# A change to a kernel

A Trainium2 kernel in Tile for eight cores. Each change is traced through the code before it is run; then its result is given, and at the end why.

## The inputs

From the reference program:

~~~python
D_MODEL = 1024
BATCH = 1
SEQ = 1024
DEPTH = 1
N_MIXERS = 2
N_HGRN = (DEPTH + N_MIXERS - 1) // N_MIXERS
N_CONV = DEPTH // N_MIXERS
HGRN_EXPAND = 128
HGRN_HEADS = D_MODEL // HGRN_EXPAND
HGRN_DK = HGRN_EXPAND
HGRN_FDIM = HGRN_HEADS * HGRN_DK
HGRN_DV = D_MODEL // HGRN_HEADS
HGRN_CHUNK = 64
CONV_WIDTH = 31
FFN_CONV_WIDTH = 3
D_FF = 2816
N_MOD = 6
EPS = 1e-6
kernel_name = "hybrid_hgrn2_conformer_convffn_adaln"
_drawn_inputs = setup_float32
def setup_float32(seed: int = 0) -> dict:
    key = jax.random.key(0)
    ks = jax.random.split(key, 24)
    D, F = D_MODEL, D_FF
    nrm = lambda k, shape, s: jax.random.normal(k, shape, jnp.float32) * s
    return {
        "x": nrm(ks[0], (BATCH, SEQ, D), 1.0),
        "c": nrm(ks[1], (BATCH, D), 1.0),
        "ada_w": nrm(ks[2], (DEPTH, D, N_MOD * D), 0.5 * D ** -0.5),
        "ada_b": nrm(ks[3], (DEPTH, N_MOD * D), 0.02),
        "pre_mix_g": 1.0 + nrm(ks[4], (DEPTH, D), 0.02),
        "post_mix_g": 1.0 + nrm(ks[5], (DEPTH, D), 0.02),
        "pre_ffn_g": 1.0 + nrm(ks[6], (DEPTH, D), 0.02),
        "post_ffn_g": 1.0 + nrm(ks[7], (DEPTH, D), 0.02),
        "hgrn_w_in": nrm(ks[8], (N_HGRN, D, 2 * HGRN_FDIM + 2 * D), D ** -0.5),
        "hgrn_lb_logits": nrm(ks[9], (DEPTH + 1, HGRN_FDIM), 1.0),
        "hgrn_gnorm_g": 1.0 + nrm(ks[10], (N_HGRN, HGRN_DV), 0.02),
        "hgrn_w_out": nrm(ks[11], (N_HGRN, D, D), D ** -0.5),
        "conv_w_in": nrm(ks[12], (N_CONV, D, 2 * D), D ** -0.5),
        "conv_b_in": nrm(ks[13], (N_CONV, 2 * D), 0.02),
        "conv_dw_w": nrm(ks[14], (N_CONV, CONV_WIDTH, D), CONV_WIDTH ** -0.5),
        "conv_dw_b": nrm(ks[15], (N_CONV, D), 0.02),
        "conv_ln_g": 1.0 + nrm(ks[16], (N_CONV, D), 0.02),
        "conv_ln_b": nrm(ks[17], (N_CONV, D), 0.02),
        "conv_w_out": nrm(ks[18], (N_CONV, D, D), D ** -0.5),
        "conv_b_out": nrm(ks[19], (N_CONV, D), 0.02),
        "ffn_w_up": nrm(ks[20], (DEPTH, D, 2 * F), D ** -0.5),
        "ffn_dw_w": nrm(ks[21], (DEPTH, FFN_CONV_WIDTH, 2 * F), FFN_CONV_WIDTH ** -0.5),
        "ffn_dw_b": nrm(ks[22], (DEPTH, 2 * F), 0.02),
        "ffn_w_down": nrm(ks[23], (DEPTH, F, D), F ** -0.5),
    }
def setup_float32(seed=0):
    import zlib
    import numpy as np
    out = dict(_drawn_inputs(seed))
    spreads = {}
    factors = {'pre_mix_g': 7.453,
     'post_mix_g': 8.0,
     'pre_ffn_g': 20.739,
     'post_ffn_g': 34.09,
     'hgrn_gnorm_g': 8.0,
     'ffn_dw_b': 21.505}
    for name, (base, spread) in spreads.items():
        noise = np.random.default_rng([zlib.crc32(name.encode()), seed]).standard_normal(out[name].shape)
        drawn = base * np.exp(spread * noise) if base else spread * noise
        out[name] = __import__('jax').numpy.asarray(drawn.astype(out[name].dtype))
    for name, factor in factors.items():
        out[name] = (out[name] * factor).astype(out[name].dtype)
    return out
def setup_inputs():
    return {k: jnp.asarray(v).astype(jnp.bfloat16) for k, v in setup_float32(0).items()}
~~~

## The kernel

This version passes the check below.

~~~python
from concourse import mybir
import concourse.bass as bass
from concourse.libnrt import PhysicalAddress, get_dma_mask_from_physical
from concourse.replica_groups import logical_to_physical_core_id
dt = mybir.dt
BF, F32 = dt.bfloat16, dt.float32
ACT = mybir.ActivationFunctionType
ALU = mybir.AluOpType
EPS = 1e-6
GROUP = [list(range(8))]
def input_shard_spec():
    return {}
def bc(ap, axis, n):
    ap = ap.unsqueeze(axis)
    shape = list(ap.shape)
    shape[axis] = n
    return ap.to_broadcast(shape)
def kernel(tc, ins, outs):
    nc = tc.nc
    v, s, g, t, sp = nc.vector, nc.scalar, nc.gpsimd, nc.tensor, nc.sync
    x = ins["x"][0]
    ada = ins["ada_w"][0]
    w_in = ins["hgrn_w_in"][0]
    wu_d = ins["ffn_w_up"][0]
    wd_d = ins["ffn_w_down"][0]
    out = outs[0][0]
    act = s.activation
    pid = sp.partition_id()
    pid_v = v.partition_id()
    pid_s = s.partition_id()
    P = tc.sbuf_pool(name="P", bufs=1)
    p = P.__enter__()
    PS = tc.psum_pool(name="PS", bufs=1)
    ps = PS.__enter__()
    M = tc.sbuf_pool(name="M", bufs=1)
    m = M.__enter__()
    def pst(shape, dty, name, tag):
        return ps.tile(shape, dty, name=name, tag=tag, bufs={"pj": 3, "kv": 2}.get(tag, 1))
    def dep(inst, prev, cls):
        tc.add_manual_dep(inst.ins, prev.ins.name, mybir.DependencyInfo(cls, mybir.DependencyReason.DATA), reason="order")
        return inst
    def after(inst, prev):
        return dep(inst, prev, mybir.DependencyClass.NoSync)
    dma_chain = []
    def wload(dst, src, gate=None, depth=2):
        d = sp.dma_start(out=dst, in_=src)
        if gate is not None:
            dep(d, gate, mybir.DependencyClass.Sync)
        elif len(dma_chain) >= depth:
            dep(d, dma_chain[-depth], mybir.DependencyClass.Sync)
        if dma_chain:
            after(d, dma_chain[-1])
        dma_chain.append(d)
    NLE = "natural_log_exp_and_others"
    tab0 = s.preload_act_table_set(NLE)
    xr = m.tile([128, 1024], BF, name="xr")
    xh = m.tile([32, 1024], BF, name="xh")
    xn = m.tile([128, 1024], BF, name="xn")
    xnT = [m.tile([128, 8, 64], BF, name=f"xnT{i}") for i in range(2)]
    for h in range(2):
        sp.dma_start(out=xr[h * 64 : (h + 1) * 64, :], in_=x[bass.ds(pid * 64 + h * 512, 64), :])
    crow = p.tile([1, 128], BF, name="crow")
    sp.dma_start(out=crow[:], in_=ins["c"][0][bass.ds(pid * 128, 128)].unsqueeze(0))
    adaA = m.tile([128, 2048], BF, name="adaA")
    sp.dma_start(out=adaA[:], in_=ada[bass.ds(pid * 128, 128), 0:2048])
    adaB = m.tile([128, 4096], BF, name="adaB")
    w4 = [m.tile([128, 8, 128], BF, name=f"w4_{n}") for n in range(4)]
    def w4src(n):
        return w_in[:, bass.ds(pid * 128 + n * 1024, 128)].rearrange("(k p) c -> p k c", p=128)
    rowA = p.tile([112, 128], BF, name="rowA")
    rowB = p.tile([88, 128], BF, name="rowB")
    rowC = p.tile([59, 128], BF, name="rowC")
    dww = ins["ffn_dw_w"][0]
    def rows(dst, lo, src, eng):
        n = src.shape[0] // 128
        eng.dma_start(out=dst[lo : lo + n, :], in_=src.rearrange("(k p) -> k p", p=128))
    sp.dma_start(out=rowC[57:59, :], in_=ins["hgrn_lb_logits"][:, bass.ds(pid * 128, 128)])
    sp.dma_start(out=w4[1][:], in_=w4src(1))
    ident = p.tile([128, 128], BF, name="ident")
    v.memset(ident[:], 1.0)
    g.affine_select(out=ident[:], in_=ident[:], pattern=[[-1, 128]], compare_op=ALU.is_equal, fill=0.0, base=0, channel_multiplier=1)
    rows(rowC, 0, ins["ada_b"][0], g)
    rows(rowC, 48, ins["pre_mix_g"][0], g)
    rows(rowC, 56, ins["hgrn_gnorm_g"][0], g)
    g.dma_start(out=xh[:], in_=x.rearrange("(b t) d -> b t d", t=64)[:, 62:64, :])
    rows(rowA, 0, ins["post_mix_g"][0], g)
    rows(rowA, 8, ins["pre_ffn_g"][0], g)
    rows(rowA, 16, ins["post_ffn_g"][0], g)
    rows(rowA, 24, ins["ffn_dw_b"][0], g)
    rows(rowA, 68, dww[2], g)
    rows(rowB, 0, dww[0], g)
    rows(rowB, 44, dww[1], g)
    hT = [m.tile([128, 8, 8, 64], BF, name=f"hT{i}") for i in range(2)]
    def tl(name, dty=BF, shape=(128, 512)):
        return m.tile(list(shape), dty, name=name, bufs=2)
    epst = p.tile([128, 1], F32, name="epst")
    v.memset(epst[:], EPS)
    one1 = p.tile([1, 1], BF, name="one1")
    v.memset(one1[:], 1.0)
    ones = p.tile([128, 128], BF, name="ones")
    v.memset(ones[:], 1.0)
    mhalf = p.tile([128, 4], F32, name="mhalf")
    v.memset(mhalf[:], -0.5)
    hmask = p.tile([128, 16], BF, name="hmask")
    v.memset(hmask[:], 1.0)
    v.memset(hmask[:, 0:2], 0.0)
    MS = tc.manual_schedule(engines={mybir.EngineType.PE})
    MS.__enter__()
    cps = pst([128, 1], F32, "cps", "tp")
    t.matmul(cps[:], crow[:], one1[:], start=True, stop=True)
    cT = p.tile([128, 2], F32, name="cT")
    v.tensor_copy(cT[:, 0:1], cps[:])
    v.tensor_scalar(cT[:, 1:2], cps[:], -80.0, None, ALU.max)
    ce = p.tile([128, 1], F32, name="ce")
    after(act(ce[:], cT[:, 1:2], ACT.Exp, scale=-1.0), tab0)
    v.tensor_scalar(ce[:], ce[:], 1.0, None, ALU.add)
    v.reciprocal(ce[:], ce[:])
    cond = p.tile([128, 1], BF, name="cond")
    v.tensor_mul(cond[:], cT[:, 0:1], ce[:])
    def matvec(adat, nj, name, tag="tp", prev=None):
        mp = pst([128, nj], F32, name + "ps", tag)
        for j in range(nj):
            a = t.matmul(mp[:, j : j + 1], adat[:, j * 128 : (j + 1) * 128], cond[:], start=True, stop=True)
            if prev is not None and j == 0:
                after(a, prev)
        mine = p.tile([128, nj], F32, name=name)
        v.tensor_copy(mine[:], mp[:])
        return mine, p.tile([128, 8, nj], F32, name=name + "e")
    ssx = m.tile([128, 3], F32, name="ssx")
    jx = xn
    after(act(jx[:, 0:512], xr[:, 0:512], ACT.Square, accum_out=ssx[:, 0:1]), tab0)
    v.scalar_tensor_tensor(jx[:, 512:1024], xr[:, 512:1024], 1.0, xr[:, 512:1024], ALU.mult, ALU.mult, accum_out=ssx[:, 1:2])
    v.tensor_add(ssx[:, 2:3], ssx[:, 0:1], ssx[:, 1:2])
    act(ssx[:, 2:3], ssx[:, 2:3], ACT.Ln, bias=epst[:], scale=1.0 / 1024)
    act(ssx[:, 2:3], ssx[:, 2:3], ACT.Exp, scale=-0.5)
    v.tensor_scalar(xn[:], xr[:], ssx[:, 2:3], None, ALU.mult)
    xnp = [pst([128, 4, 128], BF, "xnp", "pj") for _ in range(2)]
    for k in range(4):
        t.transpose(xnp[0][:, k, :], xn[:, k * 128 : (k + 1) * 128], ident[:])
    m1, m1e = matvec(adaA, 16, "mod1")
    for k in range(4, 8):
        t.transpose(xnp[1][:, k - 4, :], xn[:, k * 128 : (k + 1) * 128], ident[:])
    v.tensor_copy(xnT[0][:, 0:4, :], xnp[0][:, :, 0:64])
    s.copy(xnT[0][:, 4:8, :], xnp[1][:, :, 0:64])
    v.tensor_copy(xnT[1][:, 0:4, :], xnp[0][:, :, 64:128])
    xnT1 = s.copy(xnT[1][:, 4:8, :], xnp[1][:, :, 64:128])
    def modsum(every, nj, off, name):
        mod = p.tile([128, nj], F32, name=name + "s")
        v.tensor_reduce(mod[:], every[:].rearrange("p r j -> p j r"), mybir.AxisListType.X, ALU.add)
        v.tensor_add(mod[:], mod[:], pC[:, off : off + nj])
        return mod
    def bcast(cc, dst, srct, sem):
        return cc.remote_dma_broadcast_einops(dst, srct, remote_sem=sem, repeat="R p f -> S p R f")
    hTf = [hT[i][:].rearrange("p r k t -> p r (k t)") for i in range(2)]
    with tc.collective(replica_groups=GROUP, shared_outs=[m1e[:], hT[0][:], hT[1][:]], sems=3, stream="ag") as cc:
        n0 = bcast(cc, m1e[:], m1[:], cc.sems[0])
        n1 = bcast(cc, hTf[0], xnT[0][:].rearrange("p k t -> p (k t)"), cc.sems[1])
        n2 = bcast(cc, hTf[1], xnT[1][:].rearrange("p k t -> p (k t)"), cc.sems[2])
        cc.wait_inc(cc.sems[0], n0, acquire=[m1e[:]])
        cc.wait_inc(cc.sems[1], n1, acquire=[hT[0][:]])
        cc.wait_inc(cc.sems[2], n2, acquire=[hT[1][:]])
    pC = p.tile([128, 59], F32, name="pC")
    tpc = pst([128, 59], BF, "tpc", "tp")
    t.transpose(tpc[:], rowC[:], ident[0:59, 0:59])
    v.tensor_copy(pC[:], tpc[:])
    xT = [p.tile([128, 8, 66], BF, name=f"xT{h}") for h in range(2)]
    xp = pst([128, 8, 128], BF, "xp", "op")
    for k in range(8):
        (t.transpose(xp[:, k, :], xr[:, k * 128 : (k + 1) * 128], ident[:]))
    for h in range(2):
        s.copy(xT[h][:, :, 2:66], xp[:, :, h * 64 : (h + 1) * 64])
    def warmup(n, tag="op"):
        warm = pst([128, 512], F32, "warm", tag)
        for i in range(n):
            t.matmul(warm[:], ones[:], warm_rhs[0], start=True, stop=True)
    warm_rhs = [xr[:, 0:512]]
    mod1 = modsum(m1e, 16, 0, "mod1")
    G1 = p.tile([128, 8], F32, name="G1")
    v.scalar_tensor_tensor(G1[:], mod1[:, 8:16], 1.0, pC[:, 48:56], ALU.add, ALU.mult)
    sh1 = p.tile([128, 8], BF, name="sh1")
    v.tensor_copy(sh1[:], mod1[:, 0:8])
    pbias = [p.tile([128, 1], F32, name=f"pbias{n}") for n in range(4)]
    def prep_br(n):
        br = pst([128, 1], F32, "br", ("tp", "tp", "ao", "kv")[n])
        for k in range(8):
            t.matmul(br[:], w4[n][:, k, :], sh1[:, k : k + 1], start=(k == 0), stop=(k == 7))
        T["br", n] = br
    def prep_w(n):
        if n != 1:
            return g.tensor_mul(w4[n][:], w4[n][:], bc(G1[:], 2, 128))
        for k in range(8):
            last = v.tensor_scalar(w4[n][:, k, :], w4[n][:, k, :], G1[:, k : k + 1], None, ALU.mult)
        return last
    def prep_pb(n):
        v.tensor_copy(pbias[n][:], T["br", n][:])
    T = {}
    warmup(1, "ao")
    prep_br(1)
    warmup(2, "ao")
    gate = prep_w(1)
    prep_pb(1)
    wload(w4[2][:], w4src(2), gate=xnT1)
    wload(w4[0][:], w4src(0))
    wload(w4[3][:], w4src(3))
    wload(adaB[:], ada[bass.ds(pid * 128, 128), 2048:6144])
    wo = p.tile([128, 8, 1024], BF, name="wo", tag="wo")
    for k in range(0, 8, 2):
        wload(wo[:, k : k + 2, :], ins["hgrn_w_out"][0, k * 128 : (k + 2) * 128, :].rearrange("(k p) c -> p k c", p=128))
    wu0 = p.tile([128, 8, 2, 1408], BF, name="wu0")
    CG = [(0, 256), (256, 512), (512, 768), (768, 1024), (1024, 1408)]
    def load_wu(w, base):
        for lo, hi in CG:
            for ab in range(2):
                c0_ = ab * 2816 + base
                wload(w[:, :, ab, lo:hi], wu_d[:, c0_ + lo : c0_ + hi].rearrange("(k p) c -> p k c", p=128))
    wu0_pieces = [(ab, lo, hi) for lo, hi in CG for ab in range(2)]
    def wu0_load(n0, n1, gate=None):
        for i, (ab, lo, hi) in enumerate(wu0_pieces[n0:n1]):
            wload(
                wu0[:, :, ab, lo:hi],
                wu_d[:, ab * 2816 + lo : ab * 2816 + hi].rearrange("(k p) c -> p k c", p=128),
                gate=gate if i == 0 else None,
            )
    wu0_load(0, 3)
    amask = m.tile([128, 128], BF, name="amask")
    smask = m.tile([128, 512], BF, name="smask")
    atm = [m.tile([128, 4, 128], BF, name=f"atm{h}") for h in range(2)]
    kis = [[m.tile([128, 8, 64], BF, name=f"ki{h}_{i}") for i in range(1, 4)] for h in range(2)]
    send = [m.tile([128, 8, 66], BF, name=f"send{h}") for h in range(2)]
    sel = p.tile([16, 8, 128], BF, name="sel")
    Brow = p.tile([128, 1024], F32, name="Brow")
    g.memset(amask[:], 1.0)
    g.affine_select(out=amask[:], in_=amask[:], pattern=[[1, 128]], compare_op=ALU.is_ge, fill=0.0, base=0, channel_multiplier=-1)
    g.affine_select(out=amask[:, 64:128], in_=amask[:, 64:128], pattern=[[0, 64]], compare_op=ALU.is_ge, fill=0.0, base=-64, channel_multiplier=1)
    g.memset(smask[:], 1.0)
    g.memset(smask[:].rearrange("p (c l) -> p c l", l=64)[:, :, 0:1], 0.0)
    for h in range(2):
        g.memset(atm[h][:], 0.0)
        for i in range(2):
            g.memset(kis[h][i][:], 0.0)
    g.memset(send[0][:, 0, 0:2], 0.0)
    g.memset(sel[:], 1.0)
    g.affine_select(out=sel[:], in_=sel[:], pattern=[[-2, 8], [0, 128]], compare_op=ALU.is_ge, fill=0.0, base=0, channel_multiplier=1)
    g.affine_select(out=sel[:], in_=sel[:], pattern=[[2, 8], [0, 128]], compare_op=ALU.is_ge, fill=0.0, base=1, channel_multiplier=-1)
    lb = p.tile([128, 4], F32, name="lb")
    after(v.tensor_sub(lb[:, 0:1], pC[:, 58:59], pC[:, 57:58]), gate)
    v.tensor_scalar(lb[:, 0:1], lb[:, 0:1], 80.0, None, ALU.min)
    lastexp = act(lb[:, 0:1], lb[:, 0:1], ACT.Exp)
    v.tensor_scalar(lb[:, 0:1], lb[:, 0:1], 1.0, None, ALU.add)
    v.reciprocal(lb[:, 0:1], lb[:, 0:1])
    v.tensor_scalar(lb[:, 0:1], lb[:, 0:1], 4.54e-5, None, ALU.max)
    v.tensor_scalar(lb[:, 1:2], lb[:, 0:1], -1.0, 1.0, ALU.mult, ALU.add)
    v.memset(lb[:, 2:3], 1.0)
    lbc, omlb, onef = lb[:, 0:1], lb[:, 1:2], lb[:, 2:3]
    gn = p.tile([128, 1], F32, name="gn")
    v.tensor_copy(gn[:], pC[:, 56:57])
    vt = m.tile([128, 8, 128], BF, name="vt")
    S32 = []
    S16 = [m.tile([128, 4, 128], BF, name=f"S16_{i}", bufs=1) for i in range(4)]
    def proj_k(pp, n, h, k0):
        for k in range(k0, k0 + 4):
            t.matmul(pp[:], w4[n][:, k, :], hT[h][:, :, k, :], start=(k == 0), stop=(k == 7))
    def proj(n, h):
        pp = pst([128, 512], F32, "pj", "pj")
        proj_k(pp, n, h, 0)
        proj_k(pp, n, h, 4)
        return pp
    def vproj(h):
        pv = proj(2, h)
        vT = tl("qe")
        s.copy(vT[:], pv[:])
        return vT
    def vtrans(h, vT):
        vp = pst([128, 4, 128], BF, "vp", "tp")
        for b in range(4):
            t.transpose(vp[:, b, :], vT[:, b * 128 : (b + 1) * 128], ident[:])
        v.tensor_copy(vt[:, 4 * h : 4 * h + 4, :], vp[:])
    pf = [pst([128, 512], F32, "pj", "pj") for h in range(2)]
    xhp = pst([128, 8, 32], BF, "xhp", "op")
    for k in range(8):
        (t.transpose(xhp[:, k, :], xh[:, k * 128 : (k + 1) * 128], ident[0:32, 0:32]))
    xhs = p.tile([128, 8, 34], BF, name="xhs")
    v.memset(xhs[:, :, 0:2], 0.0)
    after(v.tensor_copy(xhs[:, :, 2:34], xhp[:]), gate)
    for h in range(2):
        (v.tensor_copy(xT[h][:, :, 0:2], xhs[:, :, bass.ds(pid_v * 2 + 16 * h, 2)]))
    hm = p.tile([128, 2], BF, name="hm")
    v.tensor_copy(hm[:], hmask[:, bass.ds(pid_v * 2, 2)])
    pA = p.tile([128, 112], F32, name="pA")
    pB = p.tile([128, 88], F32, name="pB")
    for src, dst, n in ((rowA, pA, 112), (rowB, pB, 88)):
        tp = pst([128, 112], BF, "rps", "kv")
        (t.transpose(tp[:, 0:n], src[:], ident[0:n, 0:n]))
        after(v.tensor_copy(dst[:], tp[:, 0:n]), gate)
    warmup(4, "ao")
    for h in range(2):
        proj_k(pf[h], 1, h, 0)
        proj_k(pf[h], 1, h, 4)
    offs = {1: 0, 2: 2, 3: 5}
    oR = [p.tile([128, 8, 66], BF, name=f"oR{h}") for h in range(2)]
    S32 = []
    def clamp(h):
        T["z", h] = tl("th", F32)
        v.tensor_scalar(T["z", h][:], pf[h][:], pbias[1][:], -80.0, ALU.add, ALU.max)
        act(T["z", h][:], T["z", h][:], ACT.Exp, scale=-1.0)
    def lnab(h):
        T["lb", h] = m.tile([128, 512], F32, name="lB", bufs=1)
        act(T["lb", h][:], T["z", h][:], ACT.Ln, bias=onef)
        if h:
            return
        T["lf", h] = tl("lf", F32)
        act(T["lf", h][:], T["z", h][:], ACT.Ln, scale=lbc, bias=onef)
    def rbf(h):
        T["rb", h] = m.tile([128, 512], F32, name="rb", bufs=1)
        act(T["rb", h][:], T["lb", h][:], ACT.Exp, scale=-1.0)
    def lfsub(h):
        v.tensor_sub(T["lf", h][:], T["lf", h][:], T["lb", h][:])
    def lnf(h):
        T["lf", h] = tl("lf", F32)
        act(T["lf", h][:], T["kk", h][:], ACT.Ln, scale=-1.0, bias=onef)
    def kk(h):
        T["kk", h] = m.tile([128, 512], F32, name=f"kk{h}", bufs=1) if h else m.tile([128, 512], BF, name=f"kk{h}", bufs=1)
        v.scalar_tensor_tensor(T["kk", h][:], T["z", h][:], omlb, T["rb", h][:], ALU.mult, ALU.mult)
    def scan(h):
        T["b", h] = m.tile([128, 512], F32, name="bcum", bufs=3)
        v.tensor_tensor_scan(T["b", h][:], smask[:], T["lf", h][:], 0.0, ALU.mult, ALU.add)
    def esub(h):
        b16 = T["b", h][:].rearrange("p (c l) -> p c l", l=16)
        T["e", h] = tl("lf", F32)
        v.tensor_sub(T["e", h][:].rearrange("p (c l) -> p c l", l=16), b16, bc(b16[:, :, 7], 2, 16))
    def xfac(h):
        b4 = T["b", h][:].rearrange("p (c j l) -> p c j l", j=4, l=16)
        r = b4[:, :, :, 7]
        X = tl("X", F32, (128, 8, 18))
        for i in (1, 2, 3):
            v.tensor_sub(X[:, :, offs[i] : offs[i] + i + 1], bc(r[:, :, i], 2, i + 1), r[:, :, 0 : i + 1])
        v.tensor_copy(X[:, :, 9:13], r)
        v.tensor_sub(X[:, :, 13:17], bc(b4[:, :, 3, 15], 2, 4), r)
        v.tensor_copy(X[:, :, 17], b4[:, :, 3, 15])
        T["X", h] = X
    def exps(h):
        T["ke", h], T["E", h], T["qe", h] = tl("ke"), tl("E", F32, (128, 8, 18)), tl("qe")
        act(T["ke", h][:], T["e", h][:], ACT.Exp, scale=-1.0)
        act(T["E", h][:], T["X", h][:], ACT.Exp)
        act(T["qe", h][:], T["e", h][:], ACT.Exp)
    def silu(src, name, h):
        T[name, h] = tl(name)
        act(T[name, h][:], src[:], ACT.Silu, bias=pbias[0 if name == "qs" else 3][:])
    def v4(ap):
        return ap.rearrange("p (c j l) -> p c j l", j=4, l=16)
    def ktm(h):
        T["kt", h] = tl("kt")
        v.tensor_mul(T["kt", h][:], T["kk", h][:], T["ke", h][:])
    def kendm(h):
        T["kend", h] = tl("kend")
        v.tensor_mul(v4(T["kend", h][:]), v4(T["kt", h][:]), bc(T["E", h][:, :, 13:17], 3, 16))
    def qtm(h):
        T["qt", h] = tl("qt")
        v.tensor_mul(T["qt", h][:], T["qs", h][:], T["qe", h][:])
    def qim(h):
        T["qi", h] = tl("qi")
        g.tensor_mul(v4(T["qi", h][:]), v4(T["qt", h][:]), bc(T["E", h][:, :, 9:13], 3, 16))
    def kim(h, i, eng):
        eng.tensor_mul(
            kis[h][i - 1][:].rearrange("p c (j l) -> p c j l", l=16)[:, :, 0 : i + 1, :],
            v4(T["kt", h][:])[:, :, 0 : i + 1, :],
            bc(T["E", h][:, :, offs[i] : offs[i] + i + 1], 3, 16),
        )
    def vcopy(h, pv):
        T["vT", h] = tl("osq")
        act(T["vT", h][:], pv[:], ACT.Identity, bias=pbias[2][:])
    def vtr(h):
        vp = pst([128, 4, 128], BF, "vp", "op")
        for b in range(4):
            t.transpose(vp[:, b, :], T["vT", h][:, b * 128 : (b + 1) * 128], ident[:])
        v.tensor_copy(vt[:, 4 * h : 4 * h + 4, :], vp[:])
    def kptr(h, eng=None):
        kp = pst([128, 4, 128], BF, "kp", "tp")
        for b in range(4):
            t.transpose(kp[:, b, :], T["kend", h][:, b * 128 : (b + 1) * 128], ident[:])
        T["keT", h] = tl("keT", BF, (128, 4, 128))
        (s.copy if eng is None else eng.tensor_copy)(T["keT", h][:], kp[:])
    def kvmm(h):
        T["kv", h] = []
        for half in range(2):
            kv = pst([128, 4, 128], F32, "kv", "kv")
            rows_ = slice(half * 64, half * 64 + 64)
            for b in range(4):
                t.matmul(kv[:, b, :], T["keT", h][rows_, b, :], vt[rows_, 4 * h + b, :], start=True, stop=True)
            T["kv", h].append(kv)
    def chain(h, q4):
        gi = 2 * h + q4
        S32.append(m.tile([128, 4, 128], F32, name="bcum", bufs=3))
        for c in range(4):
            cc_ = 4 * q4 + c
            kvc = T["kv", h][cc_ % 2][:, cc_ // 2, :]
            cur = S32[gi][:, c, :]
            if gi == 0 and c == 0:
                v.tensor_copy(cur, kvc)
            else:
                prev = S32[gi][:, c - 1, :] if c else S32[gi - 1][:, 3, :]
                v.scalar_tensor_tensor(cur, prev, T["E", h][:, cc_, 17:18], kvc, ALU.mult, ALU.add)
    def s16(h, q4):
        s.copy(S16[2 * h + q4][:], S32[2 * h + q4][:])
    def atmm(h):
        at = pst([128, 4, 2, 4, 16], F32, "at", "ao")
        qt5 = T["qt", h][:].rearrange("p (m c j l) -> p m c j l", c=2, j=4, l=16)
        for i in (0, 3, 2, 1):
            for b in range(4):
                lhs = T["kt", h][:, b * 128 : (b + 1) * 128] if i == 0 else kis[h][i - 1][:, 2 * b : 2 * b + 2, :].rearrange("p c l -> p (c l)")
                t.matmul(at[:, b, :, i, :], lhs, qt5[:, b, :, i, :], start=True, stop=True)
        T["at", h] = at
    def atcopy(h):
        v.copy_predicated(
            atm[h][:],
            bc(amask[:].bitcast(dt.uint16), 1, 4),
            T["at", h][:].rearrange("p m c j l -> p m (c j l)"),
        )
    def opmm(h):
        op = pst([128, 512], F32, "op", "op")
        T["op", h] = op
        for b in range(4):
            for half in range(2):
                c = 8 * h + 2 * b + half
                o_ = op[:, b * 128 + half * 64 : b * 128 + half * 64 + 64]
                t.matmul(o_, vt[:, 4 * h + b, :], atm[h][:, b, half * 64 : half * 64 + 64], start=True, stop=(c == 0))
                if c:
                    t.matmul(o_, S16[(c - 1) // 4][:, (c - 1) % 4, :], T["qi", h][:, (2 * b + half) * 64 : (2 * b + half) * 64 + 64], start=False, stop=True)
        T["osq", h] = tl("osq")
        act(T["osq", h][:], op[:], ACT.Square)
    def ogm(h):
        T["og", h] = tl("th", F32)
        v.scalar_tensor_tensor(T["og", h][:], T["op", h][:], gn[:], T["gs", h][:], ALU.mult, ALU.mult)
    def ssomm(h):
        T["sso", h] = pst([128, 4], F32, "sso", "tp")
        for b in range(4):
            t.matmul(T["sso", h][:, b : b + 1], T["osq", h][:, b * 128 : (b + 1) * 128], ones[:, 0:1], start=True, stop=True)
    def rsom(h):
        T["rsb", h] = rstd(T["sso", h], 128, 4, 1.0 / 128, "rso")
    def rsobc(h):
        T["rso", h] = pst([128, 512], F32, "rsq", "tp")
        for b in range(4):
            t.matmul(T["rso", h][:, b * 128 : (b + 1) * 128], bc(T["rsb", h][:, b], 1, 128), ident[:], start=True, stop=True)
    def sendm(h):
        v.tensor_mul(
            send[h][:, :, 2:66],
            T["og", h][:].rearrange("p (b l) -> p b l", l=64),
            T["rso", h][:].rearrange("p (b l) -> p b l", l=64),
        )
        T["sent", h] = v.tensor_copy(send[h][:, 1:8, 0:2], send[h][:, 0:7, 64:66])
        if h == 1:
            v.tensor_copy(send[1][:, 0, 0:2], send[0][:, 7, 64:66])
    def projh(n, h, part, pp=None):
        if part == 0:
            pp = pst([128, 512], F32, "pj", "pj")
        proj_k(pp, n, h, 4 * part)
        return pp
    def tab():
        s.preload_act_table_set(NLE)
    x1j = p.tile([128, 8, 2, 64], BF, name="x1j")
    h2 = [p.tile([128, 8, 66], BF, name=f"h2_{h}") for h in range(2)]
    def pt(name):
        return p.tile([128, 8, 66], BF, name=name, bufs=2)
    def colsum(sq, name):
        n = 66
        sp_ = pst([n, 1], F32, name + "p", "tp")
        for k in range(8):
            t.matmul(sp_[:], sq[:, k, :], ones[:, 0:1], start=(k == 0), stop=(k == 7))
        return rstd(sp_, n, 1, 1.0 / 1024, name)
    def rstd(sp_, n, w, scale, name):
        rs = p.tile([n, w], F32, name=name, bufs=2)
        v.tensor_scalar(rs[:], sp_[:], scale, EPS, ALU.mult, ALU.add)
        rsb = p.tile([n, w], BF, name=name + "b", bufs=2)
        g.tensor_tensor(rsb[:], rs[:], mhalf[0:n, 0:w], ALU.pow)
        return rsb
    def colbc(rsb, name):
        rp = pst([128, 66], F32, name + "q", "tp")
        t.matmul(rp[:], bc(rsb[:, 0], 1, 128), ident[0:66, 0:66], start=True, stop=True)
        return rp
    def ymm_pe(h, q, yps=None):
        yp = pst([128, 4, 66], F32, "yp", "pj")
        for i in range(4):
            mm = 4 * q + i
            for hh in range(8):
                t.matmul(yp[:, i, :], wo[:, hh, mm * 128 : (mm + 1) * 128], oR[h][:, hh, :], start=(hh == 0), stop=(hh == 7))
        if q:
            yps.append(yp)
        else:
            return pt("ysq"), pt("u"), [yp]
    def ysqm(ysq, yps, q):
        act(ysq[:, 4 * q : 4 * q + 4, :], yps[q][:], ACT.Square)
    def um(u, yps, q):
        v.tensor_mul(u[:, 4 * q : 4 * q + 4, :], yps[q][:], bc(A1[:, 4 * q : 4 * q + 4], 2, 66))
    def post_a(h, rs1, u):
        x1, xsq, xa = post_a1(h, rs1, u)
        post_a2(x1, xsq, xa)
        post_a3(x1, xa)
        return x1, xa, xsq
    def post_a1(h, rs1, u):
        x1, xsq, xa = pt("x1"), pt("xsq"), pt("ysq")
        v.tensor_mul(u[:], u[:], bc(rs1[:], 1, 8))
        v.tensor_add(x1[:], u[:], xT[h][:])
        return x1, xsq, xa
    def post_a2(x1, xsq, xa):
        act(xsq[:, 0:4, :], x1[:, 0:4, :], ACT.Square)
        v.tensor_mul(xsq[:, 4:8, :], x1[:, 4:8, :], x1[:, 4:8, :])
        v.tensor_mul(xa[:, 0:4], x1[:, 0:4], bc(A2[:, 0:4], 2, 66))
    def post_a3(x1, xa):
        g.tensor_mul(xa[:, 4:8], x1[:, 4:8], bc(A2[:, 4:8], 2, 66))
    def post_b(h, x1, xa, rs2):
        z = pt("u")
        v.tensor_mul(z[:], xa[:], bc(rs2[:], 1, 8))
        v.tensor_add(h2[h][:, 0:5, :], z[:, 0:5, :], bc(sh2[:, 0:5], 2, 66))
        g.tensor_add(h2[h][:, 5:8, :], z[:, 5:8, :], bc(sh2[:, 5:8], 2, 66))
        if h == 0:
            v.tensor_mul(h2[0][:, :, 0:2], h2[0][:, :, 0:2], bc(hm[:], 1, 8))
        g.tensor_copy(x1j[:, :, h, :], x1[:, :, 2:66])
    NS = 4
    gt = p.tile([128, 22, 2, 64], BF, name="gt")
    nup = [0]
    pend = []
    def flush():
        while pend:
            i, hs, cv = pend.pop(0)
            nh = len(hs)
            sa = p.tile([128, nh, 64], F32, name=f"sa{nh}", bufs=3)
            act(sa[:], cv[:, 0], ACT.Silu)
            g.tensor_mul(gt[:, i, hs[0] : hs[0] + nh, :], sa[:], cv[:, 1])
    def ffn_mm(i, hs):
        w, ii = (wu0, i) if i < 11 else (T["wu1"], i - 11)
        tag = ("pj", "pj", "pj", "op", "ao")[nup[0] % 5]
        nup[0] += 1
        nh = len(hs)
        up = pst([128, 2, nh, 66], F32, "up", tag)
        for ab in range(2):
            for j, h in enumerate(hs):
                for k in range(8):
                    t.matmul(up[:, ab, j, :], w[:, k, ab, ii * 128 : (ii + 1) * 128], h2[h][:, k, :], start=(k == 0), stop=(k == 7))
        return i, hs, up
    def ffn_ev(i, hs, up, mid=lambda: None):
        nh = len(hs)
        cv = p.tile([128, 2, nh, 64], F32, name=f"cv{nh}", bufs=4)
        for ab in range(2):
            ch = i + 22 * ab
            act(cv[:, ab], up[:, ab, :, 2:66], ACT.Identity, scale=pA[:, 68 + ch : 69 + ch], bias=pA[:, 24 + ch : 25 + ch])
        flush()
        for off, o in ((44, 1), (0, 0)):
            for ab in range(2):
                ch = i + 22 * ab
                if o == 0 and ab == 0:
                    mid()
                T["stt"] = v.scalar_tensor_tensor(cv[:, ab], up[:, ab, :, o : o + 64], pB[:, off + ch : off + ch + 1], cv[:, ab], ALU.mult, ALU.add)
        pend.append((i, hs, cv))
    def up_any(i, hs):
        ffn_ev(*ffn_mm(i, hs))
    def brow_t():
        hp = pst([16, 128], BF, "hp", "tp")
        t.transpose(hp[:], hl[:].rearrange("p k s -> p (k s)"), ident[:])
        return hp
    def brow(hp):
        hlT = p.tile([16, 128], BF, name="hlT")
        s.copy(hlT[:], hp[:])
        return hlT
    def brow2(hlT, hh):
        bp = pst([128, 4, 128], F32, "bp", "tp")
        for q in range(4):
            t.matmul(bp[:, q, :], sel[:, hh * 4 + q, :], hlT[:], start=True, stop=True)
        s.copy(Brow[:, hh * 512 : (hh + 1) * 512], bp[:].rearrange("p q c -> p (q c)"))
    MS2 = tc.manual_schedule(engines={mybir.EngineType.DVE, mybir.EngineType.Activation, mybir.EngineType.Pool})
    MS2.__enter__()
    clamp(0)
    lnab(0)
    rbf(0)
    clamp(1)
    lfsub(0)
    scan(0)
    lnab(1)
    prep_br(2)
    prep_w(2)
    warmup(3, "op")
    prep_br(0)
    warmup(4, "op")
    prep_w(0)
    esub(0)
    prep_pb(2)
    prep_pb(0)
    xfac(0)
    kk(0)
    v0 = projh(2, 0, 0)
    prep_br(3)
    prep_w(3)
    projh(2, 0, 1, v0)
    rbf(1)
    exps(0)
    vcopy(0, v0)
    ktm(0)
    kk(1)
    kendm(0)
    lnf(1)
    kptr(0)
    vtr(0)
    kim(0, 3, g)
    kim(0, 2, g)
    kim(0, 1, g)
    scan(1)
    kvmm(0)
    esub(1)
    q0 = proj(0, 0)
    xfac(1)
    prep_pb(3)
    chain(0, 0)
    exps(1)
    s.preload_act_table_set("silu_and_others")
    m2, m2e = matvec(adaB, 32, "mod2", "tp")
    with tc.collective(replica_groups=GROUP, shared_outs=[m2e[:]], sems=1, stream="mod2") as cc:
        n0 = bcast(cc, m2e[:], m2[:], cc.sems[0])
        cc.wait_inc(cc.sems[0], n0, acquire=[m2e[:]])
    v1 = proj(2, 1)
    silu(q0, "qs", 0)
    vcopy(1, v1)
    s16(0, 0)
    chain(0, 1)
    s16(0, 1)
    warm_rhs[0] = wo[:, 0, 0:512]
    qtm(0)
    qim(0)
    g0 = proj(3, 0)
    ktm(1)
    kendm(1)
    kptr(1)
    vtr(1)
    atmm(0)
    q1 = proj(0, 1)
    atcopy(0)
    silu(g0, "gs", 0)
    kvmm(1)
    opmm(0)
    kim(1, 3, g)
    kim(1, 2, g)
    kim(1, 1, g)
    silu(q1, "qs", 1)
    ssomm(0)
    chain(1, 0)
    rsom(0)
    ogm(0)
    g1 = proj(3, 1)
    rsobc(0)
    qtm(1)
    qim(1)
    silu(g1, "gs", 1)
    sendm(0)
    with tc.collective(replica_groups=GROUP, shared_outs=[oR[0][:]], sems=1, stream="a2a0") as cc:
        n1 = cc.remote_dma_broadcast_einops(oR[0][:], send[0][:], remote_sem=cc.sems[0], rearrange="R p S f -> S p R f")
        cc.wait_inc(cc.sems[0], n1, acquire=[oR[0][:]])
    wu0_load(3, 5, T["sent", 0])
    chain(1, 1)
    atmm(1)
    s16(1, 0)
    s16(1, 1)
    atcopy(1)
    opmm(1)
    ssomm(1)
    rsom(1)
    ogm(1)
    warmup(3, "ao")
    rsobc(1)
    sendm(1)
    with tc.collective(replica_groups=GROUP, shared_outs=[oR[1][:]], sems=1, stream="a2a1") as cc:
        n1 = cc.remote_dma_broadcast_einops(oR[1][:], send[1][:], remote_sem=cc.sems[0], rearrange="R p S f -> S p R f")
        cc.wait_inc(cc.sems[0], n1, acquire=[oR[1][:]])
    wu0_load(5, 10, T["sent", 1])
    mod2 = modsum(m2e, 32, 16, "mod2")
    A1 = p.tile([128, 8], F32, name="A1")
    v.tensor_mul(A1[:], mod2[:, 0:8], pA[:, 0:8])
    A2 = p.tile([128, 8], F32, name="A2")
    v.scalar_tensor_tensor(A2[:], mod2[:, 16:24], 1.0, pA[:, 8:16], ALU.add, ALU.mult)
    sh2 = mod2[:, 8:16]
    A3 = p.tile([128, 8], F32, name="A3")
    v.tensor_mul(A3[:], mod2[:, 24:32], pA[:, 16:24])
    hl = p.tile([128, 8, 2], BF, name="hl")
    v.tensor_copy(hl[:, :, 0], A3[:])
    v.tensor_sub(hl[:, :, 1], A3[:], hl[:, :, 0])
    warmup(4, "ao")
    ysq0, u0, yps0 = ymm_pe(0, 0)
    ysqm(ysq0, yps0, 0)
    ymm_pe(0, 1, yps0)
    um(u0, yps0, 0)
    ysqm(ysq0, yps0, 1)
    um(u0, yps0, 1)
    warmup(1, "ao")
    rs1b = colsum(ysq0, "rs1")
    warmup(1, "ao")
    ysq1, u1, yps1 = ymm_pe(1, 0)
    rs1q = colbc(rs1b, "rs1")
    x1, xsq, xa = post_a1(0, rs1q, u0)
    post_a2(x1, xsq, xa)
    ysqm(ysq1, yps1, 0)
    um(u1, yps1, 0)
    ymm_pe(1, 1, yps1)
    rs2b = colsum(xsq, "rs2")
    post_a3(x1, xa)
    ysqm(ysq1, yps1, 1)
    um(u1, yps1, 1)
    warmup(1, "kv")
    rs1b1 = colsum(ysq1, "rs1")
    rs2q = colbc(rs2b, "rs2")
    post_b(0, x1, xa, rs2q)
    warmup(2, "kv")
    rs1q = colbc(rs1b1, "rs1")
    M.__exit__(None, None, None)
    L = tc.sbuf_pool(name="L", bufs=1, reuse_waits="tile")
    l = L.__enter__()
    wu1 = T["wu1"] = l.tile([128, 8, 2, 1408], BF, name="wu1")
    wd = l.tile([128, 22, 1024], BF, name="wd")
    def load_wu1(j, gate=None):
        lo, hi = CG[j]
        for ab in range(2):
            c0_ = ab * 2816 + 1408
            wload(wu1[:, :, ab, lo:hi], wu_d[:, c0_ + lo : c0_ + hi].rearrange("(k p) c -> p k c", p=128), gate=gate if ab else None, depth=3 if j else 2)
    def load_wd(k0, k1):
        for k in range(k0, k1, 2):
            wload(wd[:, k : k + 2, :], wd_d[k * 128 : (k + 2) * 128, :].rearrange("(k p) c -> p k c", p=128), depth=3)
    every = p.tile([128, 4, 8, 256], BF, name="every", tag="wo")
    ss3 = l.tile([128, 2], F32, name="ss3")
    yb = l.tile([128, 2, 512], F32, name="yb")
    x1t = l.tile([128, 8, 128], BF, name="x1t")
    load_wu1(0)
    load_wd(0, 4)
    load_wu1(1)
    load_wd(4, 6)
    load_wu1(2)
    load_wd(6, 8)
    load_wu1(3)
    load_wd(8, 10)
    load_wu1(4)
    load_wd(10, 22)
    pa1 = post_a(1, rs1q, u1)
    m0 = ffn_mm(0, [0])
    rs2b1 = colsum(pa1[2], "rs2")
    m1 = ffn_mm(1, [0])
    ffn_ev(*m0)
    rs2q = colbc(rs2b1, "rs2")
    post_b(1, pa1[0], pa1[1], rs2q)
    m2_ = ffn_mm(2, [0])
    ffn_ev(*m1)
    ffn_ev(*m2_)
    for i in range(3, NS):
        up_any(i, [0])
    y2s = [pst([128, 512], F32, "y2", "kv") for n in range(2)]
    def down(f, n):
        t.matmul(y2s[n][:], gt[:, f].rearrange("p h t -> p (h t)"), wd[:, f, n * 512 : (n + 1) * 512], start=(f == 0), stop=(f == 21))
    order = list(range(22))
    nd = 0
    for i in range(22 - NS):
        if i < NS:
            up_any(i, [1])
        up_any(NS + i, [0, 1])
        if i == 4:
            hlT = brow(brow_t())
        if i in (6, 7):
            brow2(hlT, i - 6)
        if i == 9:
            xtp = pst([128, 8, 128], BF, "xtp", "tp")
            for q in range(8):
                t.transpose(xtp[:, q, :], x1j[:, q].rearrange("p h t -> p (h t)"), ident[:])
            s.copy(x1t[:], xtp[:])
        for _ in range(0 if i < 2 else 1):
            for n in range(2):
                down(order[nd], n)
            nd += 1
    flush()
    for n in range(2):
        for f in order[nd:]:
            down(f, n)
    for n in range(2):
        y2 = y2s[n]
        jk = l.tile([128, 512], BF, name="jk", bufs=1)
        act(jk[:], y2[:], ACT.Square, accum_out=ss3[:, n : n + 1])
        if n == 1:
            v.tensor_add(ss3[:, 0:1], ss3[:, 0:1], ss3[:, 1:2])
            v.tensor_scalar(ss3[:, 0:1], ss3[:, 0:1], 1.0 / 1024, EPS, ALU.mult, ALU.add)
            g.tensor_tensor(ss3[:, 0:1], ss3[:, 0:1], mhalf[:, 0:1], ALU.pow)
        v.tensor_mul(yb[:, n, :], y2[:], Brow[:, n * 512 : (n + 1) * 512])
    fin = l.tile([128, 4, 256], BF, name="fin")
    x1f = x1t[:].rearrange("p k c -> p (k c)")
    ybf = yb[:].rearrange("p k c -> p (k c)")
    with tc.collective(replica_groups=GROUP, shared_outs=[every[:]], sems=4, stream="fin") as cc:
        for n in range(4):
            c = slice(n * 256, (n + 1) * 256)
            v.scalar_tensor_tensor(fin[:, n, :], ybf[:, c], ss3[:, 0:1], x1f[:, c], ALU.mult, ALU.add)
        for arm in tc.SwitchCoreId([mybir.EngineType.Pool], n=128):
            rank = arm.logical % 8
            phys = [logical_to_physical_core_id(arm.logical - rank + r, arm.node_id_4) for r in range(8)]
            masks = [get_dma_mask_from_physical(phys[r], phys[0]) for r in range(8)]
            if rank:
                to = PhysicalAddress.from_phys(phys[0], node_id=arm.node_id_4)
                for n in range(4):
                    cc.remote_dma(every[:, n, rank, :], fin[:, n, :], remote_sem=cc.sems[n], pid=to.pnc, routing_id=to.rid, dma_engine_mask=masks[rank])
            else:
                cc.wait_entry_barrier(synchronizes=[every[:]])
                for n in range(4):
                    cc.wait_inc(cc.sems[n], sum(m_.bit_count() for m_ in masks[1:]), acquire=[every[:, n]])
    MS2.__exit__(None, None, None)
    MS.__exit__(None, None, None)
    for h in range(2):
        (sp if h == 0 else s).dma_start(
            cond=(pid if h == 0 else pid_s) == 0,
            out=out[h * 512 : h * 512 + 64, :].rearrange("t (n f) -> t n f", n=4),
            in_=fin[h * 64 : (h + 1) * 64],
        )
    for n in range(4):
        for h in range(2):
            (sp if h == 0 else s).dma_start(
                cond=(pid if h == 0 else pid_s) == 0,
                out=out[h * 512 + 64 : (h + 1) * 512, n * 256 : (n + 1) * 256].rearrange("(r t) f -> t r f", t=64),
                in_=every[h * 64 : (h + 1) * 64, n, 1:8],
            )
    L.__exit__(None, None, None)
    PS.__exit__(None, None, None)
    P.__exit__(None, None, None)
~~~

## The check

Each version is built for the chip and then run in the instruction-level simulator with its race detector on. The run must end, and the outputs must be finite and agree with the reference within bounds. A version can fail by a data race, a semaphore race, a deadlock, NaN or inf, wrong values, a read of memory that it has not written, or a refusal by the build. The simulator fills memory that was never written with NaN and refuses most reads of bytes that still belong to an earlier tile. Tile gives a tile its slot at its first write; tiles of one tag take their slots in the order in which the code first writes them, while other ready work may be reordered; a deadlock over slots is found when the kernel is built.

## Change 1, to the kernel above

~~~diff
--- before.py
+++ after.py
@@ -306,20 +306,15 @@
     def lnab(h):
         T["lb", h] = m.tile([128, 512], F32, name="lB", bufs=1)
         act(T["lb", h][:], T["z", h][:], ACT.Ln, bias=onef)
-        if h:
-            return
         T["lf", h] = tl("lf", F32)
         act(T["lf", h][:], T["z", h][:], ACT.Ln, scale=lbc, bias=onef)
     def rbf(h):
         T["rb", h] = m.tile([128, 512], F32, name="rb", bufs=1)
         act(T["rb", h][:], T["lb", h][:], ACT.Exp, scale=-1.0)
     def lfsub(h):
-        v.tensor_sub(T["lf", h][:], T["lf", h][:], T["lb", h][:])
-    def lnf(h):
-        T["lf", h] = tl("lf", F32)
-        act(T["lf", h][:], T["kk", h][:], ACT.Ln, scale=-1.0, bias=onef)
+        (g if h else v).tensor_sub(T["lf", h][:], T["lf", h][:], T["lb", h][:])
     def kk(h):
-        T["kk", h] = m.tile([128, 512], F32, name=f"kk{h}", bufs=1) if h else m.tile([128, 512], BF, name=f"kk{h}", bufs=1)
+        T["kk", h] = tl("kk")
         v.scalar_tensor_tensor(T["kk", h][:], T["z", h][:], omlb, T["rb", h][:], ALU.mult, ALU.mult)
     def scan(h):
         T["b", h] = m.tile([128, 512], F32, name="bcum", bufs=3)
@@ -581,6 +576,7 @@
     prep_br(0)
     warmup(4, "op")
     prep_w(0)
+    lfsub(1)
     esub(0)
     prep_pb(2)
     prep_pb(0)
@@ -590,59 +586,60 @@
     prep_br(3)
     prep_w(3)
     projh(2, 0, 1, v0)
-    rbf(1)
+    prep_pb(3)
     exps(0)
     vcopy(0, v0)
     ktm(0)
-    kk(1)
+    rbf(1)
     kendm(0)
-    lnf(1)
+    warmup(4, "op")
     kptr(0)
+    scan(1)
     vtr(0)
     kim(0, 3, g)
     kim(0, 2, g)
     kim(0, 1, g)
-    scan(1)
+    esub(1)
     kvmm(0)
-    esub(1)
     q0 = proj(0, 0)
     xfac(1)
-    prep_pb(3)
     chain(0, 0)
     exps(1)
     s.preload_act_table_set("silu_and_others")
+    chain(0, 1)
+    s16(0, 0)
+    v1 = proj(2, 1)
+    kk(1)
+    silu(q0, "qs", 0)
+    vcopy(1, v1)
+    s16(0, 1)
+    ktm(1)
+    qtm(0)
+    qim(0)
+    kendm(1)
     m2, m2e = matvec(adaB, 32, "mod2", "tp")
     with tc.collective(replica_groups=GROUP, shared_outs=[m2e[:]], sems=1, stream="mod2") as cc:
         n0 = bcast(cc, m2e[:], m2[:], cc.sems[0])
         cc.wait_inc(cc.sems[0], n0, acquire=[m2e[:]])
-    v1 = proj(2, 1)
-    silu(q0, "qs", 0)
-    vcopy(1, v1)
-    s16(0, 0)
-    chain(0, 1)
-    s16(0, 1)
-    warm_rhs[0] = wo[:, 0, 0:512]
-    qtm(0)
-    qim(0)
-    g0 = proj(3, 0)
-    ktm(1)
-    kendm(1)
+    g0 = projh(3, 0, 0)
+    atmm(0)
+    atcopy(0)
+    projh(3, 0, 1, g0)
+    silu(g0, "gs", 0)
     kptr(1)
     vtr(1)
-    atmm(0)
-    q1 = proj(0, 1)
-    atcopy(0)
-    silu(g0, "gs", 0)
-    kvmm(1)
-    opmm(0)
     kim(1, 3, g)
     kim(1, 2, g)
     kim(1, 1, g)
+    opmm(0)
+    kvmm(1)
+    warm_rhs[0] = wo[:, 0, 0:512]
+    q1 = proj(0, 1)
+    ssomm(0)
     silu(q1, "qs", 1)
-    ssomm(0)
-    chain(1, 0)
     rsom(0)
     ogm(0)
+    chain(1, 0)
     g1 = proj(3, 1)
     rsobc(0)
     qtm(1)
@@ -652,23 +649,10 @@
     with tc.collective(replica_groups=GROUP, shared_outs=[oR[0][:]], sems=1, stream="a2a0") as cc:
         n1 = cc.remote_dma_broadcast_einops(oR[0][:], send[0][:], remote_sem=cc.sems[0], rearrange="R p S f -> S p R f")
         cc.wait_inc(cc.sems[0], n1, acquire=[oR[0][:]])
-    wu0_load(3, 5, T["sent", 0])
+    wu0_load(3, 6, T["sent", 0])
     chain(1, 1)
     atmm(1)
     s16(1, 0)
-    s16(1, 1)
-    atcopy(1)
-    opmm(1)
-    ssomm(1)
-    rsom(1)
-    ogm(1)
-    warmup(3, "ao")
-    rsobc(1)
-    sendm(1)
-    with tc.collective(replica_groups=GROUP, shared_outs=[oR[1][:]], sems=1, stream="a2a1") as cc:
-        n1 = cc.remote_dma_broadcast_einops(oR[1][:], send[1][:], remote_sem=cc.sems[0], rearrange="R p S f -> S p R f")
-        cc.wait_inc(cc.sems[0], n1, acquire=[oR[1][:]])
-    wu0_load(5, 10, T["sent", 1])
     mod2 = modsum(m2e, 32, 16, "mod2")
     A1 = p.tile([128, 8], F32, name="A1")
     v.tensor_mul(A1[:], mod2[:, 0:8], pA[:, 0:8])
@@ -680,8 +664,19 @@
     hl = p.tile([128, 8, 2], BF, name="hl")
     v.tensor_copy(hl[:, :, 0], A3[:])
     v.tensor_sub(hl[:, :, 1], A3[:], hl[:, :, 0])
-    warmup(4, "ao")
+    s16(1, 1)
+    atcopy(1)
+    opmm(1)
+    ssomm(1)
+    rsom(1)
+    ogm(1)
     ysq0, u0, yps0 = ymm_pe(0, 0)
+    rsobc(1)
+    sendm(1)
+    with tc.collective(replica_groups=GROUP, shared_outs=[oR[1][:]], sems=1, stream="a2a1") as cc:
+        n1 = cc.remote_dma_broadcast_einops(oR[1][:], send[1][:], remote_sem=cc.sems[0], rearrange="R p S f -> S p R f")
+        cc.wait_inc(cc.sems[0], n1, acquire=[oR[1][:]])
+    wu0_load(6, 10, T["sent", 1])
     ysqm(ysq0, yps0, 0)
     ymm_pe(0, 1, yps0)
     um(u0, yps0, 0)
~~~

### Trace

1. Hunks in order.
- `lnab(1)` now also writes `T["lf", 1]` (tag lf). `lfsub(1)` runs on `g`. `lnf` goes. `kk` becomes `tl("kk")`, bf16, two slots.
- `lfsub(1)` is called after `prep_w(0)`.
- The middle schedule is reordered: `prep_pb(3)`, `rbf(1)`, `scan(1)`, `esub(1)` and `kk(1)` move, a `warmup(4, "op")` is added, `chain(0, 1)` precedes `s16(0, 0)`, the mod2 collective moves after `kendm(1)`, and `g0` is split around `atmm(0)`. Tags touched: pj, tp, op, ao, kv.
- The wu0 pieces become 3..5 and 6..9. `modsum(m2e…)` moves ahead of `s16(1, 1)`.
- `ymm_pe(0, 0)` moves ahead of `rsobc(1)`; the a2a1 collective follows it; two ao warmups vanish.

2. Names. Does each read have a writer? `lfsub(1)` reads `T["lf", 1]` and `T["lb", 1]`, both written by `lnab(1)` now that the early return is gone. `kk(1)` reads `T["z", 1]` (`clamp(1)`) and `T["rb", 1]` (`rbf(1)`, issued earlier). `lnf` was the only consumer needing kk before the scan, and its call is deleted. `projh(3, 0, 1, g0)` uses the tile that `projh(3, 0, 0)` returned. `T["sent", 1]` is set by `sendm(1)` before `wu0_load(6, 10, …)`. All names resolve.

3. Tag lf, two slots. First writes: lf0 in slot 0, lf1 in slot 1 (ScalarE, `lnab(1)`), e0 at `esub(0)`, e1 at `esub(1)`. e0 needs lf0 free: its readers `lfsub(0)` and `scan(0)` are earlier on VectorE. e1 needs lf1 or e0 free: the last reader of lf1 is `scan(1)`, earlier on VectorE than `esub(1)`. `scan(1)` waits for the Pool subtraction, and Pool runs prep_w(2), prep_w(0), lfsub(1), prep_w(3), kim(0). Nothing ahead of `lfsub(1)` there needs `scan(1)`: the weight products need DMA, G1 and the br matmuls. No cycle.

4. Tag lB, one slot. lb0 is read by `rbf(0)` and `lfsub(0)`; lb1 is written by `lnab(1)`, after `lfsub(0)` can run (VectorE order: clamp(0), clamp(1), lfsub(0)). VectorE's clamp(1) needs only `pf[1]` and a second th slot. lb1 then lives until `rbf(1)`, and no third lB tile exists. Tag rb: rb1 needs `kk(0)`, which precedes it on VectorE and needs only z0 and rb0. Tag th: og0 replaces z0, og1 replaces z1; `kk(1)` precedes `ogm(1)`. These slots close.

5. Engine and value of the new subtraction. `g.tensor_sub` has float32 SBUF tiles only, so the Trainium skill's GpSimd reference, which bars PSUM operands, is respected. The previous write of lf1 is on ScalarE, so this is a cross-engine dependency that Tile tracks. The value is ln(1+lb·z) − ln(1+z), equal to ln(1−kk) with kk=(1−lb)z/(1+z). z is at most exp(80), about 5.5e34, finite in fp32, and half 0 already uses this form. kk1 in bf16 now feeds only `ktm(1)`, a bf16 product; it no longer enters a logarithm. Precision is therefore no worse in kind than half 0.

6. Tag bcum, three slots: b0, b1, S0, S1, S2, S3. S1 (`chain(0, 1)`) takes b0's slot; the readers `esub(0)` and `xfac(0)` are far earlier. S2 takes b1's, read by `esub(1)` and `xfac(1)`, both before `chain(0, 0)`. S3 takes S0's; its readers are `chain(0, 1)` and `s16(0, 0)`. Does `chain(0, 1)` before `s16(0, 0)` matter? S0 and S1 occupy different slots and `s16(0, 0)` only reads S0; S3 comes at `chain(1, 1)`, well after. Good order.

7. PSUM tags.
- kv (2): two rps tiles, br3, two kv tiles for half 0, two for half 1. br3 is freed by `prep_pb(3)`, now earlier on VectorE; it waits for `prep_br(3)`, which precedes in PE order and needs only w4[3]'s DMA and sh1. kvmm(1) needs `chain(0, 0)` and `chain(0, 1)`, both earlier.
- tp (1): br0, kp0, m2ps, kp1, sso0, rso0, sso1, rso1. kp0 is freed by the ScalarE copy in `kptr(0)`; m2ps by the VectorE copy following `kendm(1)`, while `kptr(1)` on PE comes after that matvec. Does that copy wait on something behind kptr(1) on PE? VectorE ahead of it holds chain, kk(1), ktm(1), qtm(0), kendm(1); qtm(0) needs `silu(q0)`, whose matmuls precede. No.
- op (1): warm(3), warm(4), the added warm(4), vp0, vp1, op0, op1. The warm tile has no reader and frees after its matmuls; it reads `xr[:, 0:512]`, still live since M exits later, because `warm_rhs[0]` is reassigned only after `kvmm(1)`.
- ao: br2 is freed by `prep_pb(2)`; at0, then at1 after `atcopy(0)`.
- pj (3): v0, q0, v1, g0, q1, g1, yp. yp of `ymm_pe(0, 0)` takes v0's successor g0's slot, freed by `silu(g0)`, long before.

8. The split `g0`. Start is set only at k=0, and the PSUM page warns that a first_mm clears a whole bank and quadrants. `atmm(0)` writes tag ao, a different bank from pj, so the open sum survives. `projh(3, 0, 1, g0)` continues k=4..7 with start false, and `silu(g0)` follows stop. As to waits: `atmm(0)` needs qtm(0), ktm(0) and kis from kim(0, 3..1), all earlier in their queues. Nothing there waits for g0.

9. ScalarE tables. `rbf(1)` and `exps(1)` both precede `s.preload_act_table_set("silu_and_others")`; `lnf(1)` is gone. After it come copies, Silu, Identity and Square, the same kinds as before. No Exp lands behind the preload.

10. `opmm(0)`: c=0..7 reads S16[0] and S16[1], written by `s16(0, 0)` and `s16(0, 1)`, both earlier on ScalarE. osq0 takes vT0's slot, read by `vtr(0)`; osq1 takes vT1's, read by `vtr(1)` before. `opmm(1)`: c=8 reads S16[1], c=15 reads S16[3], written by `s16(1, 1)`, called just before `atcopy(1)`. `chain(1, 1)` on VectorE precedes the modsum, so even a long wait there does not starve it.

11. Cross-core waits. `modsum(m2e…)` may hold VectorE until all eight m2 broadcasts land. Each core sends mod2 after `kendm(1)`, which needs no remote data beyond the finished first gather. `ymm_pe(0, 0)` holds PE for oR[0]; each core sends send[0] after `rsobc(0)`, earlier on PE, and `sendm(0)`, earlier on VectorE than modsum. The a2a1 send needs `rsobc(1)`, behind ymm on PE, but ymm needs only a2a0. Collectives keep the order mod2, a2a0, a2a1 on every core, each with its own sems. The collective's internal waits are not printed; their ordering is unchanged. No ring.

12. wu0: pieces 0..2, 3..5, 6..9 cover ten with no gap. The first of each later group is gated on `T["sent", 0]` or `T["sent", 1]`, as before in form. Space: kk goes from 1 KiB plus 2 KiB to 2 × 1 KiB, so M shrinks.

13. Weighing: no fault was found. The riskiest new access is the Pool write of lf1, with e1 wanting a slot of the same tag; `scan(1)` placed before `esub(1)` closes it. The next is PE stalling on oR[0] ahead of `rsobc(1)`, closed by `sendm(0)` preceding on every core. The forecast is a pass, the leftover doubt lying in collective internals and in the looser timing of the schedule.

Verdict before the run: it passes the check (chance of passing: 89 in 100).

### Result

The version passed the check.

## Why change 1 passed

A near version deadlocked:

~~~text
concourse.bass_interp.DeadlockException: Deadlock detected!
Tile kv_637 (needed by I-638, InstMatmult from kernel.py::384) is waiting for a slot of tag 'kv' (without tag= or offset=, a tile's tag is its name) of pool 'PS' (bufs=2); all of that tag's slots are held by kv_506, kv_511.
If the tiles on a line above must be live at the same time, raise bufs= for their tag or give some of them another tag.
Core 0, ins I-639, InstMatmult from kernel.py::384 deadlocked waiting for instruction I-638, InstMatmult from kernel.py::384 to start in instruction I-639
[cut]
~~~

From that version to this one:

~~~diff
--- before.py
+++ after.py
@@ -618,4 +618,8 @@
     qim(0)
     kendm(1)
+    m2, m2e = matvec(adaB, 32, "mod2", "tp")
+    with tc.collective(replica_groups=GROUP, shared_outs=[m2e[:]], sems=1, stream="mod2") as cc:
+        n0 = bcast(cc, m2e[:], m2[:], cc.sems[0])
+        cc.wait_inc(cc.sems[0], n0, acquire=[m2e[:]])
     g0 = projh(3, 0, 0)
     atmm(0)
@@ -633,32 +637,4 @@
     q1 = proj(0, 1)
     ssomm(0)
-    silu(q1, "qs", 1)
-    m2, m2e = matvec(adaB, 32, "mod2", "tp")
-    with tc.collective(replica_groups=GROUP, shared_outs=[m2e[:]], sems=1, stream="mod2") as cc:
-        n0 = bcast(cc, m2e[:], m2[:], cc.sems[0])
-        cc.wait_inc(cc.sems[0], n0, acquire=[m2e[:]])
-    v1 = proj(2, 1)
-    silu(q0, "qs", 0)
-    vcopy(1, v1)
-    s16(0, 0)
-    chain(0, 1)
-    s16(0, 1)
-    warm_rhs[0] = wo[:, 0, 0:512]
-    qtm(0)
-    qim(0)
-    g0 = proj(3, 0)
-    ktm(1)
-    kendm(1)
-    kptr(1)
-    vtr(1)
-    atmm(0)
-    q1 = proj(0, 1)
-    atcopy(0)
-    silu(g0, "gs", 0)
-    kvmm(1)
-    opmm(0)
-    kim(1, 3, g)
-    kim(1, 2, g)
-    kim(1, 1, g)
     silu(q1, "qs", 1)
     rsom(0)
~~~

The easiest place to break was tag `kv`, which has two slots. `kvmm(0)` fills both with its `pst([128, 4, 128], F32, "kv", "kv")` tiles, and `kvmm(1)` needs both again. In this version both readers of the first pair, `chain(0, 0)` and `chain(0, 1)`, stand ahead of `kvmm(1)`. Neither needs any PE work behind it.

The near version still carried a leftover copy of the old schedule after `ssomm(0)`, including a second `chain(0, 1)` behind the first `kvmm(1)`. That second call reads `T["kv", 0]`, so it keeps the first pair alive. On VectorE it stands behind the copy out of `m2, m2e = matvec(adaB, 32, "mod2", "tp")`. Those matmuls stand on PE behind the stalled `kvmm(1)`, and the ring closes.

The message says that `kv_637` waits while `kv_506` and `kv_511` hold all slots. The pair is that of `kvmm(0)`, with `kv_637` the first tile of the first `kvmm(1)`. The message names the tag but not the calls, but with one number for each tile and each instruction, counting on from `kv_506` through the near version's code reaches 637 at exactly that tile. A pair left by the first `kvmm(1)` would have no reader to hold it.

Deleting the copy and placing the matvec after `kendm(1)` removes the late reader. The deciding rule, that a tile waits for a slot of its tag, comes from the message, with `"kv": 2` in the code. What this version does on a chip was not run.

The trace in hindsight. The forecast was right. Step 7 decided it: "kvmm(1) needs `chain(0, 0)` and `chain(0, 1)`, both earlier" is exactly the order that the near version broke.

Step 4: "needs only `pf[1]` and a second th slot" is false, since `clamp(1)` also reads `pbias[1]`, written earlier by `prep_pb(1)`. Also false there: `kk(0)` "needs only z0 and rb0"; it reads `omlb` too.

Step 10: "c=0..7 reads S16[0] and S16[1]" is false for c=0, which `if c:` skips; c=1 to 4 read `S16[0]`, and c=5 to 7 read `S16[1]`. Four smaller claims are also false as written. In step 4, `kk(0)` cannot precede the write of rb1 "on VectorE", because `rbf(1)` runs on ScalarE; it is only called earlier. In step 6, S0 is also read by `chain(0, 0)` itself, through `S32[gi][:, c - 1, :]`. In step 7, `prep_br(3)` needs a `kv` slot from an rps tile as well as the DMA and `sh1`. In step 11, `ymm_pe(0, 0)` needs `wo` and a `pj` slot as well as a2a0. None of these alters the outcome.

Step 11 rested on collective waits that it called not printed. The pass settles, for the simulator, its doubts over those waits and over the schedule.

To carry over. When a Tile schedule is reordered by moving calls, check that no leftover call still reads a tile of a full tag after the next tile of that tag is first written, and trace what that reader waits for on its own engine.
